# A change to a kernel

A Trainium2 kernel in Tile. Each change is traced through the code before it is run; then its result is given, and at the end why.

## The inputs

From the reference program:

~~~python
D_MODEL = 2048
BATCH = 1
SEQ = 256
DEPTH = 2
CHUNK = 64
Q_BLOCK = 128
HEAD_DIM = 128
EPS = 1e-6
A_HEADS = 6
A_DIM = A_HEADS * HEAD_DIM
B_HEADS = 6
B_Q_LORA = 512
B_KV_LORA = 256
B_NOPE = 128
B_ROPE = 64
B_V = 128
B_DIM = B_HEADS * B_V
ROPE_THETA = 10000.0
C_HEADS = 4
C_QK = 64
C_V = 2 * C_QK
C_DIM = C_HEADS * C_V
REL_BUCKETS = 32
REL_MAX_DIST = 128
D_MIX = A_DIM + B_DIM + C_DIM
IN_SIZES = (A_DIM, A_DIM, A_DIM, A_HEADS, A_DIM,
            B_Q_LORA, B_KV_LORA, B_ROPE, B_DIM,
            2 * C_HEADS * C_QK, 2 * C_HEADS * C_QK, C_DIM, C_DIM)
IN_OFFSETS = tuple(int(v) for v in np.cumsum(IN_SIZES)[:-1])
N_IN = int(sum(IN_SIZES))
DEPTH_2 = 1
HEAD_DIM_2 = 64
D_MIX_2 = D_MODEL
N_HEADS_A = (D_MIX_2 // 2) // HEAD_DIM_2
N_KV_A = N_HEADS_A // 4
WINDOW = 128
N_PREV_A = WINDOW // CHUNK
N_HEADS_B = (D_MIX_2 // 2) // HEAD_DIM_2
N_PREV_B = 8
REL_CLIP = 128
N_REL = 2 * REL_CLIP + 1
DA_Q = N_HEADS_A * HEAD_DIM_2
DA_KV = N_KV_A * HEAD_DIM_2
def setup_inputs(seed=0):
    out = dict(first_inputs(seed))
    for name, value in second_inputs(seed + 1).items():
        if name != "x":
            out[name + "_2"] = value
    return out
def setup_inputs(seed=0):
    import zlib
    import numpy as np
    out = dict(_drawn_inputs(seed))
    spreads = {}
    factors = {'norm_g': 3.295,
     'mla_q_norm_g': 8.0,
     'mla_kv_norm_g': 8.0,
     'lambda_q1': 4.225,
     'lambda_q2': 3.047,
     'lambda_k2': 3.991,
     'diff_subln_g': 7.998,
     'g_mix_2': 7.823,
     'sinks_a_2': 4.769,
     'rel_bias_b_2': 2.917,
     'g_out_a_2': 7.029,
     'g_out_b_2': 8.0,
     'g_ffn_2': 5.356,
     'b_router_group_2': 8.0,
     'b_router_expert_2': 6.731,
     'g_final_2': 8.435,
     'b_ada_final_2': 2.886}
    for name, (base, spread) in spreads.items():
        noise = np.random.default_rng([zlib.crc32(name.encode()), seed]).standard_normal(out[name].shape)
        drawn = base * np.exp(spread * noise) if base else spread * noise
        out[name] = __import__('jax').numpy.asarray(drawn.astype(out[name].dtype))
    for name, factor in factors.items():
        out[name] = (out[name] * factor).astype(out[name].dtype)
    return out
~~~

## The kernel

This version passes the check below. Parts that the changes do not touch are left out, as marked.

~~~python
import math
from contextlib import ExitStack, nullcontext
import numpy as np
import concourse.bass as bass
import concourse.tile as tile
from concourse import mybir
from concourse.bass import ds
F32 = mybir.dt.float32
F32R = mybir.dt.float32r
BF16 = mybir.dt.bfloat16
I32 = mybir.dt.int32
AF = mybir.ActivationFunctionType
OP = mybir.AluOpType
AX = mybir.AxisListType
PSUM = bass.MemoryType.PSUM
DRAM = bass.MemoryType.DRAM
P = 128
D = 2048
KT = 16
S = 256
N_IN = 6726
EPS = 1e-6
# ... lines 23 to 29 stand in the diff
    nf = np.maximum(n, 1).astype(np.float32)
    large = 8 + (np.log(nf / np.float32(8)) / np.float32(math.log(16.0)) * np.float32(8)).astype(np.int32)
    large = np.minimum(large, 15)
    return (rel > 0).astype(np.int32) * 16 + np.where(n < 8, n, large)
def make_consts():
    parts = {}
    parts["ident"] = np.eye(P, dtype=np.float32)
    r = np.arange(P)
    perm = np.zeros((P, P), np.float32)
    perm[r, r ^ 32] = 1.0
    parts["perm"] = perm
    pos = np.arange(S, dtype=np.float32)
    inv = np.power(np.float32(10000.0), -np.arange(32, dtype=np.float32) / np.float32(32)).astype(np.float32)
# ... lines 43 to 54 left out
    parts["iota"] = np.tile(1.0 + np.arange(CAP, dtype=np.float32)[None, :], (P, 1))
# ... lines 56 to 67 left out
    order = ["ident", "perm", "cosT", "sinT", "tri", "causal", "chunk", "t5", "relb0", "relb1", "relb2",
# ... lines 69 to 76 left out
CONST, COLS = make_consts()
def tile_kernel(tc, a, out, dbg=None):
    nc = tc.nc
    es = ExitStack()
    V = nc.vector
    A = nc.scalar
    G = nc.gpsimd
    T = nc.tensor
    cp = es.enter_context(tc.tile_pool(name="cp", bufs=1))
    big = es.enter_context(tc.tile_pool(name="big", bufs=1))
    wk = es.enter_context(tc.tile_pool(name="wk", bufs=2))
    sm = es.enter_context(tc.tile_pool(name="sm", bufs=4))
    pa = es.enter_context(tc.tile_pool(name="pa", bufs=2, space=PSUM))
    pss = es.enter_context(tc.tile_pool(name="pss", bufs=2, space=PSUM))
# ... lines 91 to 93 left out
        if dbg is not None and name in dbg:
            nc.sync.dma_start(dbg[name], ap)
    def rawt(shape, name):
        return big.tile(shape, F32, tag="raw", bufs=8, name=name)
    def pslot(shape, dt, name):
        return big.tile(shape, dt, tag="p", bufs=7, name=name)
    def small(n, name):
        return sm.tile([P, n], F32, tag=f"s{n}", name=name)
    cnt = [0]
    def uid(s):
        cnt[0] += 1
        return f"{s}{cnt[0]}"
# ... lines 106 to 109 left out
    def consts(names, extra=0):
        n = sum(COLS[nm][1] for nm in names)
        t = big.tile([P, n + extra], F32, tag="kk", bufs=1, name=uid("kk"))
        c0 = COLS[names[0]][0]
        nc.sync.dma_start(t[:, 0:n], a["const"][:, c0 : c0 + n])
        r, o = [], 0
        for nm in names:
            w = COLS[nm][1]
            r.append(t[:, o : o + w])
            o += w
        return r + ([t[:, o:]] if extra else [])
    x = big.tile([P, 2, D], F32, name="xres")
# ... lines 122 to 125 left out
    ident = cp.tile([P, P], F32, name="ident")
    nc.scalar.dma_start(ident, a["const"][:, 0:P])
    ones = cp.tile([P, P], F32, name="ones")
    V.memset(ones, 1.0)
    units = cp.tile([P, 32], BF16, name="units")
    u32 = wk.tile([P, 32], F32, tag="m", bufs=3, name="u32")
    V.tensor_reduce(u32, ident.rearrange("p (g c) -> p c g", c=32), axis=AX.X, op=OP.add)
    V.tensor_copy(units, u32)
    mhalf = cp.tile([P, 1], F32, name="mhalf")
    V.memset(mhalf, -0.5)
    pc = {}
    def pcols(group, name, queue):
        rows = wk.tile([P, P], F32, tag="stage", bufs=3, name="rows_" + name)
# ... lines 139 to 146 left out
        t = cp.tile([P, n_all], F32, name=name)
        ps = pt.tile([P, 512], F32, tag="tp", name="ps_" + name)
        T.transpose(ps[:, :n_all], rows[:n_all, :], ident[:n_all, :n_all])
# ... lines 150 to 158 left out
    def lambdas():
        lt = wk.tile([P, 4, 2, 64], F32, tag="stage", bufs=3, name="lam")
        for i, nm in enumerate(("lambda_q1", "lambda_k1", "lambda_q2", "lambda_k2")):
# ... lines 162 to 164 left out
        for i in (1, 2):
            lq, lk = lt[:, 2 * i - 2], lt[:, 2 * i - 1]
            V.tensor_mul(lq, lq, lk)
            ls = cp.tile([P, 2], F32, name=f"ls{i}")
# ... lines 169 to 171 left out
        nlam = cp.tile([P, 2], F32, name="nlam")
# ... lines 173 to 176 left out
    def toeplitz(lhs, rows, oh, name):
        ps = pt.tile([P, 512], F32, tag="tp", name=f"ps_{name}")
        for i, (l_, o_) in enumerate(zip(lhs, oh)):
            T.matmul(ps[:rows, :384], l_, o_, start=i == 0, stop=i == len(lhs) - 1)
        row = wk.tile([P, 384], F32, tag="stage", bufs=3, name=f"row_{name}")
# ... lines 182 to 185 left out
    def bands(t, h0, queue, name):
        bias = pslot([P, 4, 384], F32, name)
        for dst, c0, n in ((bias[:, :, 128:384], 0, 256), (bias[:, :, 0:128], 128, 128)):
            for i in range(4):
                queue.dma_start(dst[:, i], bass.AP(tensor=t.tensor, offset=t[h0 + i, 0, 127 + c0].offset,
                                                   ap=[[368, 8], [383, 16], [1, n]]))
        for c0 in (64, 320):
            G.memset(bias[0:64, :, c0 : c0 + 64], NEG)
        return bias
    def t5_table():
        oh = wk.tile([32, 384], F32, tag="stage", bufs=3, name="oh5")
# ... lines 197 to 201 left out
    def rel_table():
        rbs = wk.tile([16, 257], F32, tag="stage", bufs=3, name="rbs")
# ... lines 204 to 207 left out
        ps = pt.tile([P, 512], F32, tag="tp", name="rbT")
        for b, n in ((0, P), (1, P), (2, 1)):
            T.transpose(ps[:n, 16 * b : 16 * b + 16], rbs[:, P * b : P * b + n], ident[:16, :16])
# ... lines 211 to 217 left out
    def wsplit(view, name, n):
        t = big.tile([P, 2, 2, 512], F32R, tag="hl", bufs=3, name=name)
# ... lines 220 to 226 left out
    def mm(acc, started, w, xk, ops, last):
        for op in ops:
            kind, c, m, b, o = op[:5]
            for j, (u, v) in enumerate(PASS):
                st = b not in started
                started.add(b)
                if kind == "T":
                    T.matmul(acc[:m, b, o : o + 256], w[:, u, c : c + m], xk[v], start=st, stop=last and j == 2,
                             skip_group_check=True)
                else:
                    tb = op[5]
                    T.matmul(acc[:, b, o : o + m], xk[v][:, P * tb : P * tb + P], w[:, u, c : c + m], start=st,
                             stop=last and j == 2, skip_group_check=True)
    def accum(name=None):
        return pa.tile([P, 2, 512], F32, tag="acc", name=name or uid("acc"))
    def proj(w, n0, n, xT, ops, qs=(0, 1, 2, 3), acc=None, started=None, final=True, k0=0, splitter=None, pre=None, mid=None, by_op=False):
        acc = accum() if acc is None else acc
        started = set() if started is None else started
        for q in qs:
            raws = [wload(w, k0 + 4 * q + 2 * hf, 2, n0, n, uid("raw")) for hf in range(2)]
# ... lines 247 to 250 left out
            for hf in range(2):
                hl = (splitter or wsplit)(raws[hf], uid("hl"), n)
                hls.append(hl)
                if end and by_op:
                    continue
                for kk in range(2):
                    mm(acc, started, hl[:, :, kk, :], [xT[q][:, v, 2 * hf + kk, :] for v in range(2)], ops,
# ... lines 258 to 268 left out
    def rstd_of_sum(ss, n):
        t = small(2, uid("var"))
        V.tensor_scalar(t, ss, 1.0 / n, EPS, op0=OP.mult, op1=OP.add)
        r = sm.tile([P, 2], F32, tag="rstd", name=uid("rstd"))
        rpow(r, t)
        return r
    def rstd_of(ssq, n):
        t = small(2, uid("var"))
        V.tensor_reduce(t, ssq, axis=AX.X, op=OP.add)
        V.tensor_scalar(t, t, 1.0 / n, EPS, op0=OP.mult, op1=OP.add)
        r = sm.tile([P, 2], F32, tag="rstd", name=uid("rstd"))
        rpow(r, t)
        return r
    def bcast_T(r):
        ps = pt.tile([P, 512], F32, tag="tp", name=uid("bc"))
        for tb in range(2):
            d = wk.tile([P, P], F32, tag="m", bufs=3, name=uid("diag"))
            V.tensor_scalar_mul(d, ident, r[:, tb : tb + 1])
            T.matmul(ps[:, P * tb : P * tb + P], ones, d, start=tb == 0, stop=tb == 1, skip_group_check=True)
# ... lines 288 to 290 left out
    def xTtile(name):
        return big.tile([P, 2, 4, S], F32R, tag="xm", bufs=7, name=name)
    def square(xs, acc, eng):
        j = wk.tile([P, 512], F32, tag="stage", bufs=3, name=uid("sq"))
        if eng is A:
            A.activation(j, xs, AF.Square, accum_out=acc)
        else:
            V.scalar_tensor_tensor(j, xs, 1.0, xs, op0=OP.mult, op1=OP.mult, accum_out=acc)
    def square_strip(ssq, s):
        for tb in range(2):
            square(x[:, tb, 512 * s : 512 * s + 512], ssq[:, tb, s : s + 1], V if tb else A)
    def transpose_strip(q, gname, g0):
        t = xTtile(uid("xT"))
        for j2 in range(2):
            ps = pt.tile([P, 2, S], F32, tag="tp", name=uid("xt"))
            for j in range(2):
                k = 4 * q + 2 * j2 + j
                for tb in range(2):
                    T.transpose(ps[:, j, P * tb : P * tb + P], x[:, tb, P * k : P * k + P], ident)
# ... lines 310 to 316 left out
    def silu_T(dst, ps, rbc, nb):
        gh = wk.tile([P, 2, S], F32, tag="stage", bufs=3, name=uid("gh"))
        V.scalar_tensor_tensor(gh[:, :nb], ps, 0.5, rbc.unsqueeze(1).to_broadcast([P, nb, S]), op0=OP.mult, op1=OP.mult)
        th = wk.tile([P, 2, S], F32, tag="stage", bufs=3, name=uid("th"))
        A.activation(th[:, :nb], gh[:, :nb], AF.Tanh)
        V.scalar_tensor_tensor(dst, th[:, :nb], 1.0, gh[:, :nb], op0=OP.add, op1=OP.mult)
    def evac_T(dst, ps, rbc, nb, p=P):
        V.tensor_mul(dst, ps, rbc[:p].unsqueeze(1).to_broadcast([p, nb, S]))
    def scores(terms):
        ps = pss.tile([P, 512], F32, tag="s", name=uid("s"))
# ... lines 327 to 332 left out
    def scores_pair(pair):
        pss_ = [pss.tile([P, 512], F32, tag="s", name=uid("s")) for _ in pair]
        for b, c0, n in ((0, 0, 128), (1, 128, 256)):
            for i in range(len(pair[0])):
                for ps, terms in zip(pss_, pair):
                    q_, k_ = terms[i]
                    T.matmul(ps[:, c0 : c0 + n], q_(b), k_[:, 0:n], start=b + i == 0, stop=i == len(terms) - 1,
                             skip_group_check=True)
# ... lines 341 to 344 left out
    def softmax(t, scale, sink=None):
        mn = small(2, uid("mn"))
        for b, c0, c1 in QB:
            V.tensor_reduce(mn[:, b : b + 1], t[:, c0:c1], axis=AX.X, op=OP.min)
        se = small(2, uid("se"))
        for b, c0, c1 in QB:
            A.activation(t[:, c0:c1], t[:, c0:c1], AF.Exp, bias=mn[:, b : b + 1], scale=-1.0,
                         accum_out=se[:, b : b + 1])
# ... lines 353 to 356 left out
        for b, c0, c1 in QB:
            A.activation(t[:, c0:c1], t[:, c0:c1], AF.Copy, scale=r[:, b : b + 1])
    def transpose_P(t):
        ps = pt.tile([P, 512], F32, tag="tp", name=uid("pT"))
        for i in range(3):
            T.transpose(ps[:, P * i : P * i + P], t[:, P * i : P * i + P], ident)
        pT = wk.tile([P, 384], F32, tag="pT", bufs=2, name=uid("pTs"))
# ... lines 364 to 371 left out
        return big.tile([P, 2, 4, S], F32R, tag="xm", bufs=7, name=name)
# ... lines 373 to 401 left out
        A.activation(cth, cc, AF.Tanh, scale=0.5)
        V.scalar_tensor_tensor(cth, cth, 1.0, cc, op0=OP.add, op1=OP.mult)
# ... lines 404 to 408 left out
        rows = wk.tile([32, P], F32, tag="stage", bufs=3, name=uid("mrow"))
        nc.gpsimd.dma_start(rows, modd[v0 : v0 + 2, :].rearrange("v (k p) -> (v k) p", p=P))
        ps = pt.tile([P, 512], F32, tag="tp", name=uid("mcol"))
# ... lines 412 to 418 left out
        rows = wk.tile([12, 512], F32, tag="stage", bufs=3, name=uid("mquad"))
        nc.gpsimd.dma_start(rows[0:8, :], modd[v0 : v0 + 2, :].rearrange("v (m c) -> (v m) c", m=4))
        nc.gpsimd.dma_start(rows[8:12, :], a[gname][0].rearrange("(m c) -> m c", m=4))
        ps = pt.tile([P, 512], F32, tag="tp", name=uid("mqc"))
# ... lines 423 to 428 left out
    def ada_gen():
        for v in (1, 0, 2, 4, 3, 5, 7, 6):
            w, n0 = (a["w_ada_2"][0], D * v) if v < 6 else (a["w_ada_final_2"], D * (v - 6))
            acc = wk.tile([P, D], F32, tag="ada", bufs=1, name=uid("ada"))
            for k in range(KT):
                ck = cact[:, k : k + 1]
                for h in range(2):
                    raw = rawt([P, 1024], uid("raw"))
# ... lines 437 to 445 left out
            for s in range(4):
                T.matmul(ps[32 * s : 32 * s + 32, :], ones[:, 0:32], acc[:, 512 * s : 512 * s + 512], start=True, stop=True,
                         skip_group_check=True)
            row = wk.tile([P, 512], F32, tag="stage", bufs=3, name=uid("arow"))
# ... lines 450 to 468 left out
        while v is None or v not in ada_done:
# ... lines 470 to 473 left out
    def layer(l, xT, ssq):
# ... lines 475 to 480 left out
        def latent(w0, nb, extra, **kw):
# ... lines 482 to 484 left out
            def spl(view, name, n):
                hl = wsplit(view, name, n)
# ... lines 487 to 495 left out
        def latent_rstd(t, nb):
            ps = pt.tile([P, 512], F32, tag="tp", name=uid("lss"))
            for i in range(nb):
                sq = wk.tile([P, S], F32, tag="m", bufs=3, name=uid("lsq"))
# ... lines 500 to 512 left out
        acc = latent(3078, 4, False)
# ... lines 514 to 516 left out
        acc, started = accum(), set()
# ... lines 518 to 542 left out
        def uq():
            qn = pslot([P, 6, S], F32, uid("qn"))
            for u in range(3):
                acc = accum()
                started = set()
                for hf in range(2):
                    hl = big.tile([P, 2, 2, 512], F32R, tag="hl", bufs=3, name=uid("hl"))
                    raw = wload(a["w_uq"][l], 2 * hf, 2, 384 * u, 384, uid("raw"))
                    v4 = raw.rearrange("p k (h c) -> p k h c", h=2)
# ... lines 552 to 565 left out
        def ukv():
            kn = pslot([P, 6, S], F32, uid("kn"))
            vb = pslot([P, 2, 768], F32, uid("vb"))
            for u in range(3):
                raw = wload(a["w_ukv"][l], 0, 2, 512 * u, 512, uid("raw"))
                hl = wsplit(raw, uid("hl"), 512)
# ... lines 572 to 610 left out
        for h in range(6):
# ... lines 612 to 619 left out
            pT = transpose_P(t)
# ... lines 621 to 625 left out
        acc = proj(w_in, 1536, 512, xT, nb_ops(0, 512))
        for tb in range(2):
            A.activation(va[:, tb, 0:512], acc[:, tb, :], AF.Copy, scale=rstd[:, tb : tb + 1])
        acc = proj(w_in, 2048, 262, xT, nb_ops(0, 262))
        bf = cst["bf"][:, 6 * l : 6 * l + 6]
        lf = sm.tile([P, 2, 6], F32, tag="lf", bufs=2, name=uid("lf"))
        for tb in range(2):
# ... lines 633 to 636 left out
        A.activation(fe, fe, AF.Exp, scale=-1.0)
        A.activation(fe, fe, AF.Ln, bias=1.0)
        V.scalar_tensor_tensor(lf, lf, 0.0, fe, op0=OP.min, op1=OP.subtract)
# ... lines 640 to 655 left out
        for h in range(6):
# ... lines 657 to 661 left out
            pT = transpose_P(t)
# ... lines 663 to 680 left out
        acc = proj(w_in, 5702, 512, xT, nb_ops(0, 512))
        for tb in range(2):
# ... lines 683 to 689 left out
        acc = proj(w_in, 6214, 512, xT, nb_ops(0, 512))
        for tb in range(2):
            gh = wk.tile([P, 512], F32, tag="stage", bufs=3, name=uid("gh"))
            A.activation(gh, acc[:, tb, :], AF.Copy, scale=rh[:, tb : tb + 1])
            th = wk.tile([P, 512], F32, tag="stage", bufs=3, name=uid("th"))
# ... lines 695 to 700 left out
        for h in range(4):
            ts_, rs = [], []
            halves = [slice(64 * i, 64 * i + 64) for i in range(2)]
            for ps in scores_pair([[(qsl(cqh[z, h, :]), ckh[z, h, :])] for z in halves]):
# ... lines 705 to 707 left out
                ts_.append(t)
# ... lines 709 to 712 left out
            for b, c0, c1 in QB:
                V.scalar_tensor_tensor(t1[:, c0:c1], t1[:, c0:c1], r1[:, b : b + 1], t2[:, c0:c1], op0=OP.mult, op1=OP.add)
            pT = transpose_P(t1)
            o = pt.tile([P, 512], F32, tag="tp", name=uid("oc"))
            vh = [vc[:, b, P * h : P * h + P] for b in range(2)]
            T.matmul(o[:, 0:P], pT[:, 0:128], vh[0], start=True, stop=True, skip_group_check=True)
            T.matmul(o[:, P:S], pT[:, 128:256], vh[0], start=False, stop=False, skip_group_check=True)
            T.matmul(o[:, P:S], pT[:, 256:384], vh[1], start=False, stop=True, skip_group_check=True)
            ssq = small(2, uid("css"))
            j = wk.tile([P, S], F32, tag="m", bufs=3, name=uid("cj"))
            for tb in range(2):
                A.activation(j[:, P * tb : P * tb + P], o[:, P * tb : P * tb + P], AF.Square, accum_out=ssq[:, tb : tb + 1])
            r = rstd_of(ssq.unsqueeze(2), P)
# ... lines 726 to 730 left out
            for tb in range(2):
                T.transpose(ps[:, P * tb : P * tb + P], m[:, P * tb : P * tb + P], ident)
            split(mT[3][:, 0, h, :], mT[3][:, 1, h, :], ps[:, :S])
            tick(2 * HEAD)
        ssq = sm.tile([P, 2, 4], F32, tag="ssq", name=uid("ssq"))
# ... lines 736 to 741 left out
        def fin(s):
            if l == 1:
                gf = wk.tile([P, 512], F32, tag="stage", bufs=3, name=uid("gf"))
                nc.sync.dma_start(gf, a["final_norm_g"][512 * s : 512 * s + 512].unsqueeze(0).to_broadcast([P, 512]))
            with tc.high_priority():
                for tb in range(2):
                    xs = x[:, tb, 512 * s : 512 * s + 512]
                    V.tensor_add(xs, accs[s][:, tb, :], xs)
                    square(xs, ssq[:, tb, s : s + 1], V if l == 1 and s == 3 and tb else A)
                    if l == 1:
                        V.tensor_mul(xs, xs, gf)
                        square(xs, ssq1[:, tb, s : s + 1], V if tb else A)
            if l == 0:
                nxT.append(transpose_strip(s, "norm_g", 16))
        ssq1 = sm.tile([P, 2, 4], F32, tag="ssq", name=uid("ssq"))
# ... lines 757 to 771 left out
    V.scalar_tensor_tensor(A1, A1, 1.0, cols("g_mix_2", KT), op0=OP.add, op1=OP.mult)
    with tc.high_priority():
        vs = []
        for ss in (ssq, ssq1):
            t = small(2, uid("rr_s"))
            V.tensor_reduce(t, ss, axis=AX.X, op=OP.add)
            vs.append(t)
        V.tensor_scalar(vs[0], vs[0], 1.0 / D, EPS, op0=OP.mult, op1=OP.add)
        t = small(2, "rr_t")
        V.tensor_scalar_mul(t, vs[0], EPS)
        chain = V.scalar_tensor_tensor(t, vs[1], 1.0 / D, t, op0=OP.mult, op1=OP.add)
        rr = sm.tile([P, 2], F32, tag="rstd", name="rr")
        rpow(rr, t)
        rstd = sm.tile([P, 2], F32, tag="rstd", name="rstd")
# ... lines 786 to 788 left out
    for q in range(4):
        t = xTtile(uid("hT"))
        for j2 in range(2):
            ps = pt.tile([P, 2, S], F32, tag="tp", name=uid("ht"))
            for j in range(2):
                k = 4 * q + 2 * j2 + j
                for tb in range(2):
                    T.transpose(ps[:, j, P * tb : P * tb + P], x[:, tb, P * k : P * k + P], ident)
# ... lines 797 to 804 left out
        hT.append(t)
    for tb in range(2):
# ... lines 807 to 809 left out
    def qsplit(view, name, n):
        t = big.tile([P, 2, 2, 512], F32R, tag="hl", bufs=3, name=name)
# ... lines 812 to 816 left out
    absm, iota, down, rest = consts(["absm", "iota", "down32"], KT * 36 + 324)
    wr = rest[:, 0 : KT * 36].rearrange("p (k n) -> p k n", k=KT)
    sink, nsink, br = rest[:, 576:592], rest[:, 592:608], rest[:, 608:644]
    strib, onesb = [rest[:, c : c + 64].bitcast(BF16) for c in (644, 708)]
    stri = wk.tile([P, P], F32, tag="stage", bufs=3, name="stri")
# ... lines 822 to 828 left out
    def put_pair(mts, k, o, gname, sqacc):
# ... lines 830 to 833 left out
        sq = wk.tile([P, S], F32, tag="m", bufs=3, name=uid("osq"))
        A.activation(sq, o[:, :S], AF.Square)
        G.tensor_tensor(sqacc, sqacc, sq, op=OP.add)
    def out_rstd(sqacc):
        ps = pt.tile([P, 512], F32, tag="tp", name=uid("os"))
        for tb in range(2):
            T.matmul(ps[:, tb : tb + 1], sqacc[:, P * tb : P * tb + P], ones[:, 0:1], start=tb == 0, stop=tb == 1,
                     skip_group_check=True)
        return rstd_of_sum(ps[:, 0:2], 1024)
    def pv_pair(pTs, vs):
        o = pt.tile([P, 512], F32, tag="tp", name=uid("op"))
        for i in range(2):
            half = slice(64 * i, 64 * i + 64)
            T.matmul(o[half, :S], vs[i][0], pTs[i][:, 0:256], start=True, stop=False, skip_group_check=True)
            T.matmul(o[half, P:S], vs[i][1], pTs[i][:, 256:384], start=False, stop=True, skip_group_check=True)
# ... lines 849 to 855 left out
    def b_pair(jp, mts, qb, kb, vb, sq, bias):
        pTs = []
        halves = [slice(64 * i, 64 * i + 64) for i in range(2)]
        for i, ps in enumerate(scores_pair([[(qsl(qb[z, jp % 4, :]), kb[z, jp % 4, :])] for z in halves])):
# ... lines 860 to 863 left out
            pTs.append(transpose_P(t))
        c = 64 * (2 * jp % 8)
        vs = [[vb[:, tb, c + 64 * i : c + 64 * i + 64] for tb in range(2)] for i in range(2)]
        put_pair(mts, jp, pv_pair(pTs, vs), "g_out_b_2", sq)
        tick(PAIR)
    def a_pair(jp, mts, qa, ka, va, sq):
        g = jp // 2
        half = slice(64 * (g % 2), 64 * (g % 2) + 64)
        pTs = []
        for i in range(2):
# ... lines 874 to 879 left out
            for b, c0, c1 in QB:
                V.tensor_reduce(mn[:, b : b + 1], t[:, c0:c1], axis=AX.X, op=OP.min)
            V.tensor_scalar(mn, mn, sc, nsink[:, h : h + 1], op0=OP.mult, op1=OP.min)
            se = small(2, uid("se"))
            for b, c0, c1 in QB:
                A.activation(t[:, c0:c1], t[:, c0:c1], AF.Exp, bias=mn[:, b : b + 1], scale=-sc,
                             accum_out=se[:, b : b + 1])
# ... lines 887 to 892 left out
            pTs.append(transpose_P(t))
        vh = [va[:, tb, 64 * g : 64 * g + 64] for tb in range(2)]
        put_pair(mts, jp, pv_pair(pTs, [vh, vh]), "g_out_a_2", sq)
# ... lines 896 to 898 left out
        acc = proj(w_in, n0, 512, hT, tb_ops(4), splitter=splitter)
# ... lines 900 to 904 left out
    for u in range(2):
        mT2b.append(mtile(uid("oT")))
# ... lines 907 to 910 left out
        acc = proj(w_in, 3584 + 512 * u, 512, hT, nb_ops(0, 512))
# ... lines 912 to 918 left out
    for gp in range(2):
        mT2.append(mtile(uid("oT")))
# ... lines 921 to 941 left out
    V.scalar_tensor_tensor(G2, G2, 1.0, gffn, op0=OP.add, op1=OP.mult)
    for c0, c1, nm in ((0, 4, "w_router_group_2"), (4, 36, "w_router_expert_2")):
        src = a[nm][0].rearrange("(m p j) n -> p m j n", p=P, j=4)
        for m_ in range(4):
            nc.sync.dma_start(wr[:, 4 * m_ : 4 * m_ + 4, c0:c1], src[:, m_])
# ... lines 947 to 949 left out
    for k in range(KT):
        T.matmul(psb[:, 0:36], m2[:, k : k + 1].to_broadcast([P, P]), wr[:, k, :], start=k == 0, stop=k == KT - 1)
    V.tensor_add(br, br, psb[:, 0:36])
    ssq2 = sm.tile([P, 2, 4], F32, tag="ssq", name="ssq2")
    psl = pss.tile([P, 512], F32, tag="s", name="psl")
    def add_half(s, acc, r):
        for tb in range(2):
            xs = x[:, tb, 512 * s : 512 * s + 512]
            u = wk.tile([P, 512], F32, tag="stage", bufs=3, name=uid("u"))
            V.scalar_tensor_tensor(u, acc[:, tb, :], r[:, tb : tb + 1], gt1(s), op0=OP.mult, op1=OP.mult)
            V.tensor_add(xs, xs, u)
    for s in range(4):
        add_half(s, proj(a["w_out_2"][0], 512 * s, 512, mT2b, nb_ops(0, 512), qs=(0, 1), k0=8), rb_)
    wtags = ["xm"] * 5 + ["hl", "ada", "hl", "hl"]
    wbufs = {"raw": 8, "hl": 3, "xm": 7, "ada": 1}
    wn = [0]
    def etile(shape, tag=None):
        if tag is None:
            tag = wtags[wn[0] % len(wtags)]
            wn[0] += 1
        return (wk if tag == "ada" else big).tile(shape, F32, tag=tag, bufs=wbufs[tag], name=uid("ew"))
    def eload(src, shape, tag=None):
        t = etile(shape, tag)
        nc.sync.dma_start(t, src)
        return t
# ... lines 975 to 979 left out
    def load_gu(e, chunks):
        r = {}
        for v, k0, nk, pre in chunks:
            w = a[("w_gate_2", "w_up_2")[v]][0, e]
            t = pslot([P, nk, 512], F32, uid("ewp")) if pre else etile([P, nk, 512], "xm" if e == 1 and k0 == 0 else None)
            k = k0
            while k < k0 + nk:
                n = min(4 - k % 4, k0 + nk - k)
                nc.sync.dma_start(t[:, k - k0 : k - k0 + n, :], gu_rows(w, k // 4)[:, k % 4 : k % 4 + n, :])
                k += n
            for k in range(nk):
                r[v, k0 + k] = t[:, k, :]
        return r
    def load_d(e):
        r = {}
        for f in range(4):
            for h in range(2):
                t = eload(a["w_down_2"][0, e, P * f : P * f + P, 1024 * h : 1024 * h + 1024], [P, 1024], "raw")
# ... lines 998 to 1005 stand in the diff
        square_strip(ssq2, s)
        for j2 in range(2):
            ps = pt.tile([P, 2, S], F32, tag="tp", name=uid("x2t"))
            for j in range(2):
                k = 4 * s + 2 * j2 + j
                for tb in range(2):
                    T.transpose(ps[:, j, P * tb : P * tb + P], quads(x[:, tb, :], k), ident)
            for j in range(2):
                k = 4 * s + 2 * j2 + j
                h = wk.tile([P, S], F32, tag="m", bufs=3, name=uid("xg"))
                if j == 0:
                    A.activation(h, ps[:, j, :], AF.Copy, scale=G2[:, k : k + 1])
                else:
                    V.tensor_scalar_mul(h, ps[:, j, :], G2[:, k : k + 1])
                for tb in range(2):
                    T.matmul(psl[:, 64 * tb : 64 * tb + 36], h[:, P * tb : P * tb + P], wr[:, k, :], start=k + tb == 0,
                             stop=k == KT - 1, skip_group_check=True)
    dump("x2", x)
    ada_finish()
    rstd2 = rstd_of(ssq2, D)
    rscr = wk.tile([P, 512], F32, tag="stage", bufs=3, name="rscr")
# ... lines 1027 to 1032 left out
    for tb in range(2):
# ... lines 1034 to 1036 left out
    def first_max(v, shape, name):
# ... lines 1038 to 1044 left out
        V.tensor_reduce(view(m, 1), v, axis=AX.X, op=OP.max)
        eq = view(rtile(outer // 2 * n, name + "e"), n)
        V.tensor_tensor(eq, v, wide(m), op=OP.is_equal)
        dn = down[:, 32 - n : 32].unsqueeze(1)
        if len(shape) == 4:
            dn = dn.unsqueeze(1)
        V.tensor_mul(eq, eq, dn.to_broadcast(shape))
        km = rtile(outer // 2, name + "k")
        V.tensor_reduce(view(km, 1), eq, axis=AX.X, op=OP.max)
        V.tensor_tensor(eq, eq, wide(km), op=OP.is_equal)
# ... lines 1055 to 1065 left out
    V.tensor_tensor(mask4, p1, p2, op=OP.add)
# ... lines 1067 to 1070 left out
    T.matmul(psr[:, 0:64], strib, maskb, start=True, stop=False, skip_group_check=True)
    T.matmul(psr[:, 32:64], onesb, maskb[:, 0:32], start=False, stop=True, skip_group_check=True)
    T.matmul(psr[:, 64:128], onesb, maskb, start=False, stop=True, skip_group_check=True)
# ... lines 1074 to 1077 left out
    V.tensor_reduce(pg, dg, axis=AX.X, op=OP.add)
    tops = rtile(2, "tops")
    for j, m_ in enumerate((m1_, m2_)):
# ... lines 1081 to 1086 left out
    dn = rtile(1, "dn").rearrange("p b o -> p (b o)")
    V.scalar_tensor_tensor(dn, ew, 1.0, pg, op0=OP.add, op1=OP.mult)
    w1 = rtile(1, "w1").rearrange("p b o -> p (b o)")
    V.reciprocal(w1, dn)
    V.tensor_mul(ew, ew, w1)
    comb = rest[:, 836:900].rearrange("p (b n) -> p b n", b=2)
    for p_, w_ in ((p1, w1), (p2, ew)):
        V.tensor_tensor(p_, p_, ogw, op=OP.mult)
        V.tensor_tensor(p_, p_, w_.unsqueeze(2).unsqueeze(3).to_broadcast(G4), op=OP.mult)
    V.tensor_tensor(comb.rearrange("p b (g e) -> p b g e", g=4), p1, p2, op=OP.add)
    dump("comb", comb)
    slot = rest[:, 772:836].rearrange("p (b n) -> p b n", b=2)
    V.scalar_tensor_tensor(slot, psr[:, 0:64].rearrange("p (b e) -> p b e", b=2), 1.0, mask, op0=OP.add, op1=OP.mult)
    cnt_f = cp.tile([P, 1], F32, name="cnt_f")
# ... lines 1101 to 1103 left out
    V.tensor_reduce(cnt_f, both, axis=AX.X, op=OP.max)
# ... lines 1105 to 1107 left out
    def gt2(s):
        return gt2A[:, 512 * s : 512 * s + 512] if s < 3 else gtB[:, 1, :]
    xe_m = [pslot([P, 12, P], F32, uid("xe")) for _ in range(2)]
    xe_t = pslot([P, 3, 4, P], F32, "xet")
    y_m = [pslot([P, 3, 512], F32, uid("y")) for _ in range(2)]
    def xe(i, k):
        return xe_m[i][:, k, :] if k < 12 else xe_t[:, i, k - 12, :]
    def yv(i, s):
        return y_m[i][:, s, :] if s < 3 else gtB[:, 2 * i, :]
    def gather(slots, weights, i, n):
        oh = wk.tile([P, 2, n * CAP], F32, tag="rbc", bufs=3, name=uid("oh"))
        ow = wk.tile([P, 2, n * CAP], F32, tag="m", bufs=3, name=uid("ow"))
        for tb in range(2):
            o3 = oh[:, tb, :].rearrange("p (e c) -> p e c", e=n)
            V.tensor_tensor(o3, slots[:, tb, :].unsqueeze(2).to_broadcast([P, n, CAP]),
                            iota.unsqueeze(1).to_broadcast([P, n, CAP]), op=OP.is_equal)
        m = n * CAP
        ps = pt.tile([P, 512], F32, tag="tp", name=uid("rs"))
        for tb in range(2):
            T.matmul(ps[:, :m], rstd2[:, tb : tb + 1].to_broadcast([P, P]), oh[:, tb, :],
# ... lines 1128 to 1134 stand in the diff
                V.tensor_tensor(ow[:, tb, :].rearrange("p (e c) -> p e c", e=n), o3,
                                weights[:, tb, :].unsqueeze(2).to_broadcast([P, n, CAP]), op=OP.mult)
            ps = pt.tile([P, 512], F32, tag="tp", name=uid("owT"))
            for tb in range(2):
                T.transpose(ps[:m, P * tb : P * tb + P], ow[:, tb, :], ident)
            A.copy(C, ps[:m, 0:256])
        def quarter(k4):
            if k4 == 3:
                weights_T()
            ps = pt.tile([P, 512], F32, tag="tp", name=uid("xg"))
            for j in range(4):
                k = 4 * k4 + j
                for tb in range(2):
                    T.matmul(ps[:, m * j : m * j + m], quads(x[:, tb, :], k), oh[:, tb, :], start=j + tb == 0,
                             stop=tb == 1, skip_group_check=True)
            for j in range(4):
                k = 4 * k4 + j
                dst = xe(i, k)[:, :m]
# ... lines 1153 to 1189 stand in the diff
            T.matmul(ps, C[:n, P * tb : P * tb + P], yv(i, s)[:n, :], start=True, stop=True)
            d = dst(tb)[:, 512 * s : 512 * s + 512]
            if first:
                A.copy(d, ps)
            else:
                V.tensor_add(d, d, ps)
    gu0.update(load_gu(0, GU0[6:]))
    d0 = load_d(0)
    def rows(c, t):
        for s in range(4):
            d = wk.tile([P, 4, P], F32, tag="stage", bufs=3, name=uid("rd"))
            V.tensor_tensor(d, ident.unsqueeze(1).to_broadcast([P, 4, P]),
                            c[:, 4 * s : 4 * s + 4].unsqueeze(2).to_broadcast([P, 4, P]), op=OP.mult)
# ... lines 1203 to 1208 stand in the diff
        rv = nc.values_load(cnt_i[0:1, 0:1], min_val=0, max_val=S)
# ... lines 1210 to 1295 stand in the diff
        for tb in range(2):
            xs = x[:, tb, c]
            V.scalar_tensor_tensor(xs, xs, rstd3[:, tb : tb + 1], hf[:, c], op0=OP.mult, op1=OP.add)
            if s == 0:
                nc.sync.dma_start(ov[:, tb, c], xs)
        if s:
            nc.sync.dma_start(ov[:, :, c], x[:, :, c])
    es.close()
INS = ['x', 'norm_g', 'w_in', 'b_forget', 'mla_q_norm_g', 'w_uq', 'mla_kv_norm_g', 'w_ukv', 'lambda_q1', 'lambda_k1',
       'lambda_q2', 'lambda_k2', 'diff_subln_g', 'rel_bias', 'w_out', 'final_norm_g', 'c_2', 'w_ada_2', 'b_ada_2',
       'g_mix_2', 'w_in_2', 'sinks_a_2', 'rel_bias_b_2', 'g_out_a_2', 'g_out_b_2', 'w_out_2', 'g_ffn_2',
       'w_router_group_2', 'b_router_group_2', 'w_router_expert_2', 'b_router_expert_2', 'w_gate_2', 'w_up_2',
       'w_down_2', 'w_ada_final_2', 'b_ada_final_2', 'g_final_2']
def kernel(**inputs):
# ... lines 1310 to 1319 left out
    out = nc.dram_tensor("out_0_dram", (1, S, D), F32, kind="ExternalOutput").ap()
# ... lines 1321 to 1324 left out
~~~

## The check

Each version is built for the chip and then run in the instruction-level simulator with its race detector on. The run must end, and the outputs must be finite and agree with the reference within bounds. A version can fail by a data race, a semaphore race, a deadlock, NaN or inf, wrong values, a read of memory that it has not written, or a refusal by the build. The simulator fills memory that was never written with NaN and refuses most reads of bytes that still belong to an earlier tile. Tile gives a tile its slot at its first write; tiles of one tag take their slots in the order in which the code first writes them, while other ready work may be reordered; a deadlock over slots is found when the kernel is built. The race detector takes semaphore waits and drains, with what follows from them, as order. Queue order serves between TensorE's matmuls and transposes, except in the row-tile case below; on another engine it does not order a compute instruction's write after an earlier compute instruction's read, whatever the distance. It also counts as data races, when nothing orders them, two engines on one PSUM bank and 32-partition quadrant, reads included; two matmuls from different row tiles of one tiling mode into one bank and quadrant; and two Pool instructions in which different Q7 cores both read or both write the same 16 partitions, the cores being counted from each operand's start partition. A wait on an engine's compute instruction covers its earlier compute instructions. Most reads of SBUF or PSUM bytes last written under another tensor's name are refused, padding included.

## Change 1, to the kernel above

~~~diff
--- before.py
+++ after.py
@@ -23,7 +23,8 @@
 NEG = 1.0e30
 DEPTH = 2
 NE = 32
-CAP = 64
+CAP = 32
+NQ = P // CAP
 CONST_COLS = {}
 def _t5_bucket(rel):
     n = np.abs(rel)
@@ -998,8 +999,8 @@
                 for s in range(2):
                     r[f, 2 * h + s] = t[:, 512 * s : 512 * s + 512]
         return r
-    def load_d_strip(e, c0, n, f):
-        return eload(a["w_down_2"][0, e, P * f : P * f + 2 * P, c0 : c0 + n].rearrange("(f p) n -> p f n", p=P), [P, 2, n], "raw" if c0 < 1792 else None)
+    def load_d_strip(e, c0, n, f, nf):
+        return eload(a["w_down_2"][0, e, P * f : P * (f + nf), c0 : c0 + n].rearrange("(f p) n -> p f n", p=P), [P, nf, n], "raw")
     gu0 = load_gu(0, GU0[:6])
     for s in range(4):
         add_half(s, proj(a["w_out_2"][0], 512 * s, 512, mT2, nb_ops(0, 512), qs=(0, 1), by_op=s == 3), ra)
@@ -1128,7 +1129,7 @@
                      start=tb == 0, stop=tb == 1, skip_group_check=True)
         rs = wk.tile([P, m], F32, tag="pT", bufs=2, name=uid("rsb"))
         A.copy(rs, ps[:, :m])
-        C = wk.tile([m, S], F32, tag="t", bufs=3, name=uid("C"))
+        C = wk.tile([m, S], F32, tag="t" if n > 1 else "pT", bufs=3 if n > 1 else 2, name=uid("C"))
         def weights_T():
             for tb in range(2):
                 o3 = oh[:, tb, :].rearrange("p (e c) -> p e c", e=n)
@@ -1153,37 +1154,41 @@
                 V.scalar_tensor_tensor(dst, ps[:, m * j : m * j + m], G2[:, k : k + 1], rs, op0=OP.mult, op1=OP.mult)
                 A.activation(dst, dst, AF.Identity, bias=m2[:, k : k + 1])
         return C, quarter
-    def expert_gu(i, b, gu, quarter=None):
+    def expert_gu(i, b, gu, quarter=None, nxt=None):
         ps = pss.tile([P, 512], F32, tag="s", name=uid("gu"))
         if quarter:
             quarter(0)
-        for k in range(KT):
+        for k in range(0, KT, 2):
             if quarter and k % 4 == 0 and k < 12:
                 quarter(k // 4 + 1)
             for v in range(2):
-                T.matmul(ps[64 * v : 64 * v + 64, :], xe(i, k)[:, CAP * b : CAP * b + CAP], gu(v, k),
-                         start=k == 0, stop=k == KT - 1, skip_group_check=True)
+                for d in range(2):
+                    c = CAP * (2 * v + d)
+                    T.matmul(ps[c : c + CAP, :], xe(i, k + d)[:, CAP * b : CAP * b + CAP], gu(v, k + d),
+                             start=k == 0, stop=k == KT - 2, skip_group_check=True)
+            if nxt and k % 4 == 2:
+                nxt(k // 4)
         g = wk.tile([P, 512], F32, tag="stage", bufs=3, name=uid("gus"))
         A.copy(g, ps)
         ps = pt.tile([P, 512], F32, tag="tp", name=uid("guT"))
         for f in range(4):
-            T.transpose(ps[:, P * f : P * f + P], g[:, P * f : P * f + P], ident)
-        v4 = ps.rearrange("p (f c) -> p f c", f=4)
+            T.matmul(ps[:, 2 * CAP * f : 2 * CAP * f + 2 * CAP], g[:, P * f : P * f + P], fold, start=f == 0, stop=True,
+                     skip_group_check=True)
+        v4 = ps[:, : 8 * CAP].rearrange("p (f c) -> p f c", f=4)
         th = wk.tile([P, 4, CAP], F32, tag="m", bufs=3, name=uid("eth"))
         A.activation(th, v4[:, :, 0:CAP], AF.Tanh, scale=0.5)
         V.scalar_tensor_tensor(th, th, 1.0, v4[:, :, 0:CAP], op0=OP.add, op1=OP.mult)
         aT = wk.tile([P, 4, CAP], F32, tag="m", bufs=3, name=uid("aT"))
         V.scalar_tensor_tensor(aT, th, 0.5, v4[:, :, CAP : 2 * CAP], op0=OP.mult, op1=OP.mult)
         return aT
-    def down(acc, aT, wd, i, b, fs, ss):
-        for f in fs:
-            for s in ss:
-                T.matmul(acc[64 * (s % 2) : 64 * (s % 2) + 64, s // 2, :], aT[:, f, :], wd(f, s),
-                         start=f == 0, stop=f == 3, skip_group_check=True)
-        if fs[-1] == 3:
-            for s in ss:
-                h = slice(64 * (s % 2), 64 * (s % 2) + 64)
-                V.tensor_mul(yv(i, s)[64 * b : 64 * b + 64, :], acc[h, s // 2, :], gt2(s)[h, :])
+    def down(acc, aT, wd, i, b):
+        for f in range(4):
+            for s in range(4):
+                T.matmul(acc[CAP * s : CAP * s + CAP, 0, :], aT[:, f, :], wd(f, s), start=f == 0, stop=f == 3,
+                         skip_group_check=True)
+        for s in range(4):
+            h = slice(CAP * s, CAP * s + CAP)
+            V.tensor_mul(yv(i, s)[CAP * b : CAP * b + CAP, :], acc[h, 0, :], gt2(s)[h, :])
     def combine(C, i, n, s, dst, first=False):
         for tb in range(2):
             ps = pss.tile([P, 512], F32, tag="s", name=uid("cb"))
@@ -1203,6 +1208,9 @@
             ps = pt.tile([P, 512], F32, tag="tp", name=uid("rw"))
             T.matmul(ps, ones, d.rearrange("p a b -> p (a b)"), start=True, stop=True)
             A.copy(t[:, 512 * s : 512 * s + 512], ps)
+    fold = cp.tile([P, 2 * CAP], F32, name="fold")
+    idq = ident.rearrange("p (v d c) -> p v d c", v=2, d=2)
+    V.tensor_add(fold.rearrange("p (v c) -> p v c", v=2), idq[:, :, 0, :], idq[:, :, 1, :])
     def overflow(y):
         cnt_i = cp.tile([P, 1], I32, name="cnt_i")
         V.tensor_copy(cnt_i, cnt_f)
@@ -1210,86 +1218,91 @@
         with tc.If(rv > CAP):
             sd = dr.tile([2, 2, P, NE], F32, name="slotd")
             for j, t_ in ((0, slot), (1, comb)):
-                nc.sync.dma_start(sd[j].rearrange("b p e -> p b e"), t_)
+                nc.gpsimd.dma_start(sd[j].rearrange("b p e -> p b e"), t_)
             with tc.For_i(0, NE, 1) as e:
                 so = sm.tile([P, 2, 2], F32, tag="so", bufs=2, name="so")
-                nc.sync.dma_start(so, sd[:, :, :, ds(e, 1)].rearrange("j b p o -> p j (b o)"))
+                nc.gpsimd.dma_start(so, sd[:, :, :, ds(e, 1)].rearrange("j b p o -> p j (b o)"))
                 for rnd in range(1, S // CAP):
                     V.tensor_scalar_add(so[:, 0, :], so[:, 0, :], -float(CAP))
                     C, quarter = gather(so[:, 0, :].unsqueeze(2), so[:, 1, :].unsqueeze(2), 0, 1)
                     def gu(v, k):
                         t = wk.tile([P, 512], F32, tag="stage", bufs=3, name=uid("ow"))
                         m = k // 4
-                        nc.sync.dma_start(t, a[("w_gate_2", "w_up_2")[v]][0, ds(e, 1), 512 * m : 512 * m + 512, :]
-                                          .rearrange("o (p j) n -> p j (o n)", j=4)[:, k % 4, :])
+                        nc.gpsimd.dma_start(t, a[("w_gate_2", "w_up_2")[v]][0, ds(e, 1), 512 * m : 512 * m + 512, :]
+                                            .rearrange("o (p j) n -> p j (o n)", j=4)[:, k % 4, :])
                         return t
                     aT = expert_gu(0, 0, gu, quarter)
                     def wd(f, s):
                         t = wk.tile([P, 512], F32, tag="stage", bufs=3, name=uid("ow"))
-                        nc.sync.dma_start(t, a["w_down_2"][0, ds(e, 1), P * f : P * f + P, 512 * s : 512 * s + 512]
+                        nc.gpsimd.dma_start(t, a["w_down_2"][0, ds(e, 1), P * f : P * f + P, 512 * s : 512 * s + 512]
                                           .rearrange("o p n -> p (o n)"))
                         return t
-                    down(accum(), aT, wd, 0, 0, range(4), range(4))
+                    down(accum(), aT, wd, 0, 0)
                     for s in range(4):
                         combine(C, 0, CAP, s, lambda tb: y[tb])
-    LAST = NE // 2 - 1
-    for pr in range(LAST + 1):
-        i = pr % 2
-        C, quarter = gather(slot[:, :, 2 * pr : 2 * pr + 2], comb[:, :, 2 * pr : 2 * pr + 2], i, 2)
-        aTs = []
-        for b in range(2):
-            e = 2 * pr + b
+    def quad(q):
+        return gather(slot[:, :, NQ * q : NQ * q + NQ], comb[:, :, NQ * q : NQ * q + NQ], q % 2, NQ)
+    LAST = NE // NQ - 1
+    C, quarter = quad(0)
+    for q in range(LAST + 1):
+        i = q % 2
+        for b in range(NQ):
+            e = NQ * q + b
             gw = gu0 if e == 0 else gu1 if e == 1 else load_gu(e, GU) if e > 2 else {**gu2, **load_gu(2, GU[2:])}
             if e == 0:
                 gu1 = load_gu(1, GU)
                 gu2 = load_gu(2, GU[:2])
-            aT = expert_gu(i, b, lambda v, k: gw[v, k], None if b else quarter)
-            aTs.append(aT)
+            nxt = None
+            if b == NQ - 1 and q < LAST:
+                C_next, nxt = quad(q + 1)
+            aT = expert_gu(i, b, lambda v, k: gw[v, k], None if e else quarter, nxt)
             if e == NE - 6:
                 mod_cols(6)
                 V.scalar_tensor_tensor(modc[7], modc[7], 1.0, cols("g_final_2", KT), op0=OP.add, op1=OP.mult)
-            if e == NE - 4:
+            if e == NE - 3:
+                for tb in range(2):
+                    V.tensor_add(x[:, tb, :], x[:, tb, :], y[tb])
                 gf, hf = [big.tile([P, D], F32, tag="xm", bufs=7, name=n) for n in ("gf", "hf")]
                 rows(modc[7], gf)
                 rows(modc[6], hf)
-                wtags[:] = ["xm"] * 3 + ["hl", "ada", "hl", "hl"]
-            if e == NE - 2:
-                for tb in range(2):
-                    V.tensor_add(x[:, tb, :], x[:, tb, :], y[tb])
-            if pr < LAST:
+            if e < NE - 1:
                 wd = load_d(e) if e else d0
-                down(accum(), aT, lambda f, s: wd[f, s], i, b, range(4), range(4))
-        if pr == 0:
+                down(accum(), aT, lambda f, s: wd[f, s], i, b)
+        if q == 0:
             y = [big.tile([P, D], F32, tag="xm", bufs=7, name=f"y{tb}") for tb in range(2)]
-        if pr < LAST:
+        if q < LAST:
             for s in range(4):
-                combine(C, i, P, s, lambda tb: y[tb], pr == 0)
-        if pr == 0:
+                combine(C, i, P, s, lambda tb: y[tb], q == 0)
+            C = C_next
+        if q == 2:
             overflow(y)
-    STRIPS = ((0, 512), (512, 512), (1024, 512), (1536, 256), (1792, 256))
-    ssq3 = sm.tile([P, 2, len(STRIPS)], F32, tag="ssq3", bufs=1, name="ssq3")
-    for z, (c0, n) in enumerate(STRIPS):
-        s, o = c0 // 512, c0 % 512
-        wd = [[load_d_strip(NE - 2 + b, c0, n, 2 * j) for b in range(2)] for j in range(2)]
-        ps = pa.tile([P, 2, 512], F32, tag="acc", name=uid("dn"))[:, 0, :n]
+    STRIPS = ((0, 1024), (1024, 512), (1536, 512))
+    ssq3 = sm.tile([P, 2, 4], F32, tag="ssq3", bufs=1, name="ssq3")
+    for c0, n in STRIPS:
+        m = n // 4
+        nf = 1024 // n
+        wd = [load_d_strip(NE - 1, c0, n, f, nf) for f in range(0, 4, nf)]
+        ps = pa.tile([P, 2, 512], F32, tag="acc", name=uid("dn"))[:, 0, :m]
         for f in range(4):
-            for b in range(2):
-                T.matmul(ps[64 * b : 64 * b + 64, :], aTs[b][:, f, :], wd[f // 2][b][:, f % 2, :], start=f == 0, stop=f == 3,
-                         skip_group_check=True)
-        yz = yv(i, s)[:, o : o + n]
-        V.tensor_mul(yz, ps, gt2(s)[:, o : o + n])
-        xs = [x[:, tb, c0 : c0 + n] for tb in range(2)]
-        for tb in range(2):
-            ps = pss.tile([P, 512], F32, tag="s", name=uid("cb"))
-            T.matmul(ps[:, :n], C[:, P * tb : P * tb + P], yz, start=True, stop=True)
-            V.tensor_add(xs[tb], xs[tb], ps[:, :n])
-            j = wk.tile([P, 512], F32, tag="stage", bufs=3, name=uid("sq"))
-            A.activation(j[:, :n], xs[tb], AF.Square, accum_out=ssq3[:, tb, z : z + 1])
-        if z == len(STRIPS) - 1:
-            with tc.high_priority():
-                rstd3 = rstd_of(ssq3, D)
-        for tb in range(2):
-            V.tensor_mul(xs[tb], xs[tb], gf[:, c0 : c0 + n])
+            for v in range(4):
+                T.matmul(ps[CAP * v : CAP * v + CAP, :], aT[:, f, :], wd[f // nf][:, f % nf, m * v : m * v + m], start=f == 0,
+                         stop=f == 3, skip_group_check=True)
+        for v in range(4):
+            s, o = (c0 + m * v) // 512, (c0 + m * v) % 512
+            h = slice(CAP * v, CAP * v + CAP)
+            V.tensor_mul(yv(i, s)[P - CAP : P, o : o + m], ps[h, :], gt2(s)[h, o : o + m])
+        for s in range(c0 // 512, (c0 + n) // 512):
+            xs = [x[:, tb, 512 * s : 512 * s + 512] for tb in range(2)]
+            for tb in range(2):
+                ps = pss.tile([P, 512], F32, tag="s", name=uid("cb"))
+                T.matmul(ps, C[:, P * tb : P * tb + P], yv(i, s), start=True, stop=True)
+                V.tensor_add(xs[tb], xs[tb], ps)
+                square(xs[tb], ssq3[:, tb, s : s + 1], A)
+            if s == 3:
+                with tc.high_priority():
+                    rstd3 = rstd_of(ssq3, D)
+            for tb in range(2):
+                V.tensor_mul(xs[tb], xs[tb], gf[:, 512 * s : 512 * s + 512])
     ov = out[0].rearrange("(b p) d -> p b d", p=P)
     for s in range(4):
         c = slice(512 * s, 512 * s + 512)
~~~

### Trace

1. The diff, hunk by hunk.
 - `CAP` goes from 64 to 32 and `NQ = 4`. The `iota` constant narrows to 32 columns.
 - `load_d_strip` takes `nf` row blocks and always uses tag `raw`.
 - `C` uses tag `pT` (2 slots) for n = 1, otherwise `t`.
 - `expert_gu` steps k by 2 into four 32-row column tiles, calls `nxt`, and uses `fold` in place of transposes.
 - `down` uses bank 0 of `acc`, with one quadrant per s.
 - New tile `fold` in `cp`.
 - The DMAs in `overflow` move to the GpSimd queue.
 - The main loop runs 8 groups of four experts, gathers one group ahead, adds `y` to x at e = 29, and runs `overflow` after q = 2.
 - The tail runs three strips for expert 31 only.

2. Does narrowing `CAP` break a shape? In `gather`, n = 4 gives m = 128, so `oh` is [128,2,128], as 2 x 64 was. Each quarter fills 4 x 128 = 512 PSUM columns, one bank. With n = 1, m = 32. `iota` is tiled from `CAP` and `COLS` comes from `make_consts`; `rest` begins after the constants and its fixed offsets end at 900 = 16*36 + 324. The shapes agree.

3. Gate and up matmuls. For k = 0: v=0,d=0 writes rows 0:32 from `xe(i,0)`; v=0,d=1 writes 32:64 from `xe(i,1)`; v=1 writes 64:96 and 96:128. Each has `start=k == 0`, so each quadrant is started once; the Trainium skill's PSUM page says a `first_mm` clears only the bank times the written quadrants, so no start erases a neighbour. k = 2 to 12 accumulate; k = 14 stops with k+d = 14 and 15. All 16 contraction blocks are covered, evens in d=0 and odds in d=1. All contractions span 128 partitions, hence one row tile; only column tiles differ, at legal starts 0/32/64/96.

4. Who writes `fold` before its first read? `V.tensor_add(fold..., idq[:, :, 0, :], idq[:, :, 1, :])` is traced before `overflow` and the loop, which are the callers of `expert_gu`. `fold[p, 32v+c]` is 1 for p = 64v+c and for p = 64v+32+c, which are exactly the d=0 and d=1 rows of half v. Both SBUF inputs start at partition 0.

5. The fold matmuls. `g` is fully written by `A.copy(g, ps)`, since four quadrants were filled. Outputs are columns 64f:64f+64 of one bank. Only f = 0 starts; later ones meet clear bits in disjoint columns and overwrite. `v4` covers 8*32 = 256 columns; per f the first 32 are gate, the next 32 up. `th` and `aT` are [128,4,32]. Correct.

6. `down`: `aT[:, f, :]` is [128,32], output quadrant s of `acc[:, 0, :]`, f = 0 starts and f = 3 stops. The multiply reads `acc[h, 0, :]` and `gt2(s)[h, :]`, both at partition 32s, and writes `yv(i, s)` at 32b. One input is PSUM, so the two-SBUF-input quadrant hazard is absent. The gate was already sliced per partition half in the old code, and the new h keeps its column range. The rows that fill `gt2A` themselves are not shown.

7. Is the gathered group ready and not overwritten? For q = 0, `quad(0)` runs before the loop and `quarter` in expert 0: `quarter(0)`, then quarters 1, 2, 3 at k = 0, 4, 8. At e = 3, `quad(1)` is made and `nxt(0..3)` run at k = 2, 6, 10, 14, writing parity 1 while expert 3 reads parity 0. At e = 15, `quad(4)` writes parity 0, last read by q = 2 or by `overflow`; both precede it and dependency tracking orders them. At e = 27, `quad(7)`; at e = 31, q = LAST yields no `nxt`. `C = C_next` follows the combine, so the combine for q uses its own `C`.

8. Do slots cycle? Two live `C` tiles fit `t` with 3. `rs` in `pT` dies after quarter 3; in `overflow`, `rs` and `C` alternate in two slots, each round's `rs` dead before the next is needed. In `m`, `ow` is first written in quarter 3, then `th` and `aT`; the previous `aT` was consumed by the previous `down`. `nxt` holds a `pss` tile open but allocates only `tp`, which its own V and A reads free. No circular wait appears.

9. x is changed at e = 29 by `V.tensor_add(x[:, tb, :], x[:, tb, :], y[tb])`. Could a gather still read plain x? The last gather finished in expert 27. Could `y` still be incomplete? The q = 6 combine also closes at e = 27, and q = 7 goes straight into x in the tail. `overflow` added into `y` after q = 2. Nothing is lost.

10. The `xm` tag: five weight slots plus two `y`. At e = 29 `y` is read for the last time before `gf` and `hf` first write, so seven still suffices without shortening `wtags`. The next weights come after in code order and wait on earlier work only.

11. `overflow` at q = 2 uses index 0: `xe` and `yv` of q = 2 have been consumed, while prepared group 3 sits in index 1 and its `C` in `t`. Rounds 1 to 7 cover slots 33 to 256. `combine(C, 0, CAP, ...)` reads 32 rows of `C` and of `yv`, which `down` wrote with b = 0. `gu` and `wd` take one `stage` tile per matmul, consumed immediately. These are plain uncast copies, which SWDGE allows.

12. Tail. (0,1024): m = 256, nf = 1, four raw tiles; v = 0..3 give (s,o) = (0,0), (0,256), (1,0), (1,256). (1024,512): m = 128, nf = 2, two tiles, o = 0, 128, 256, 384 in s = 2. (1536,512) likewise, s = 3. Eight tiles of 4 KiB match `raw` with 8 slots. Rows 96:128 of `yv(1, s)` are written; rows 0:96 came from experts 28 to 30. `ssq3` has all four strips before `rstd_of` at s = 3. `aT` is expert 31's and survives in `m`, as `square` uses `stage`.

13. Space: `fold` adds 256 bytes per partition; `ssq3` shrinks. The total cannot be formed from the printed lines.

14. Forecast: no fault was found. The riskiest access is the index-0 `xe`/`yv` reuse by `overflow` while group 3 is already gathered; `quad(q)` with `q % 2` closes it. Remaining doubt lies in the unseen space total and in the dynamic loop on the GpSimd queue. The version is expected to pass.

Verdict before the run: it passes the check (chance of passing: 80 in 100).

### Result

The version passed the check. It also gave the right result on a Trainium2 chip.

## Why change 1 passed

A near version deadlocked:

~~~text
DeadlockException: Deadlock detected!
Tile C2521_15884 (needed by I-15856, BassTileConditionalBlock from kernel.py::1218) is waiting for a slot of tag 't' of pool 'wk' (bufs=3); only 1 of that tag's slots is held (by C2489_15659), but this control-flow block can't start until as many are free as its body uses.
Tile ew3044_17871 (needed by I-17872, InstDMACopy from kernel.py::989) is waiting for a slot of tag 'xm' of pool 'big' (bufs=7); all of that tag's slots are held by ew3021_17771, ew3022_17773, ew3023_17775, ew3028_17785, ew3043_17869, y0_14814, y1_14815.
[cut]
~~~

From that version to this one:

~~~diff
--- before.py
+++ after.py
@@ -1130,5 +1130,5 @@
         rs = wk.tile([P, m], F32, tag="pT", bufs=2, name=uid("rsb"))
         A.copy(rs, ps[:, :m])
-        C = wk.tile([m, S], F32, tag="t", bufs=3, name=uid("C"))
+        C = wk.tile([m, S], F32, tag="t" if n > 1 else "pT", bufs=3 if n > 1 else 2, name=uid("C"))
         def weights_T():
             for tb in range(2):
~~~

The easiest place to break was the slot supply of `overflow`. Its body sits under `tc.If(rv > CAP)`, and `C_next, nxt = quad(q + 1)` has already produced group 3's `C` when `overflow(y)` is reached after q = 2. That `C` holds one of the three slots of tag `t`. It is released only after the combine of q = 3, which follows the block in code and adds into the same `y`.

The rule comes from the message: a control-flow block "can't start until as many are free as its body uses". The near version gave the seven per-round `C` tiles tag `t` as well. One slot was held, by C2489_15659 (likely group 3's `C`), and the two free ones were not enough, so the body needed three. The block waits for a slot that only later code frees.

The line `tag="t" if n > 1 else "pT", bufs=3 if n > 1 else 2` moves the n = 1 tiles to `pT`. Group 3's `rs`, also in `pT`, is last read in quarter 3 at expert 11, so both slots can be free. Inside the body `rs` and `C` alternate there. The second wait, for `xm`, is likely a consequence: `y0` and `y1` plus five weight tiles fill its seven slots.

The trace in hindsight. Step 8 decided it, though incompletely: it noted that `rs` and `C` alternate in two `pT` slots, but never asked which slots the conditional block needs free while group 3's `C` is held. Step 11 stated that this `C` sits in `t` and drew no consequence.

Step 8 is false in "allocates only `tp`": `nxt(3)` runs `weights_T`, which first writes `ow` and `C`, so slots of `m` and `t` are taken there too.

Step 14 named index-0 `xe`/`yv` reuse as the riskiest access; the near run shows it was the `t` slots. Its space doubt rested on left-out lines, and the result settles it, as well as the doubt over building the GpSimd-queue loop. Whether any run entered `overflow` is not shown.

To carry over. When a change makes a tile ahead of a Tile conditional block and uses it after the block, count for each tag the body uses the slots still held there; the body may need all of them free. Give the body's tiles a tag that nothing holds across the block.
